# A change to a kernel

A Trainium2 kernel in raw Bass. Each change is traced through the code before it is run; then its result is given, and at the end why.

## The inputs

From the reference program:

~~~python
D_MODEL = 1024
BATCH = 1
SEQ = 512
DEPTH = 2
HEAD_DIM = 64
GRID_W = 64
MEM_LEN = 256
Q_BLOCK = 128
ROPE_THETA = 10000.0
EPS = 1e-6
NEG = -1e30
A_HEADS = 8
A_KV_HEADS = 2
B_HEADS = 8
B_KV_HEADS = 2
B_WINDOW = 128
C_HEADS = 8
C_Q_RANK = 256
C_KV_RANK = 128
C_NOPE = 64
C_ROPE = 32
C_V = 64
D_HEADS = 8
D_WIN_R = 8
D_WIN_C = 16
X_HEADS = 4
X_HEAD_DIM = 128
D_FF = -(-8 * D_MODEL // (3 * 256)) * 256
AB_SIZES = (A_HEADS * HEAD_DIM, A_KV_HEADS * HEAD_DIM, A_KV_HEADS * HEAD_DIM,
            B_HEADS * HEAD_DIM, B_KV_HEADS * HEAD_DIM, B_KV_HEADS * HEAD_DIM)
CD_SIZES = (C_Q_RANK, C_KV_RANK, C_ROPE,
            D_HEADS * HEAD_DIM, D_HEADS * HEAD_DIM, D_HEADS * HEAD_DIM)
IN_AB = sum(AB_SIZES)
IN_CD = sum(CD_SIZES)
MIX_AB = (A_HEADS + B_HEADS) * HEAD_DIM
MIX_CD = C_HEADS * C_V + D_HEADS * HEAD_DIM
DEPTH_2 = 1
N_BRANCH = 3
MIX_W = D_MODEL // 2
RWKV_HEAD = 64
RWKV_HEADS = MIX_W // RWKV_HEAD
RWKV_DECAY_RANK = 64
RWKV_A_RANK = 64
RWKV_G_RANK = 128
def setup_inputs(seed=0):
    out = dict(first_inputs(seed))
    for name, value in second_inputs(seed + 1).items():
        if name != "x":
            out[name + "_2"] = value
    return out
def setup_inputs(seed=0):
    import zlib
    import numpy as np
    out = dict(_drawn_inputs(seed))
    spreads = {}
    factors = {'g_mix': 2.736,
     'g_qa': 8.0,
     'g_ka': 8.0,
     'sink_b': 8.0,
     'g_cq': 8.0,
     'g_ckv': 5.859,
     'rpb_d': 4.681,
     'g_xq': 4.938,
     'g_mem': 3.441,
     'norm_mix_2': 3.113,
     'rw_w_up_2': 3.531,
     'rw_a0_2': 5.598,
     'rw_k_k_2': 64.0,
     'rw_k_a_2': 8.0,
     'rw_ln_w_2': 42.718,
     'rw_ln_b_2': 45.898,
     's5_a_re_2': 64.0,
     's5_a_im_2': 38.792,
     's5_b_re_2': 55.264,
     's5_b_im_2': 55.472,
     's5_c_re_2': 55.024,
     's5_c_im_2': 55.2,
     's5_log_step_2': 40.088,
     's5_b_glu_2': 64.0,
     'gla_norm_2': 7.718,
     'norm_mem_2': 8.0,
     'norm_xattn_2': 8.0,
     'norm_ffn_2': 17.846,
     'ffn_conv_b_2': 18.183,
     'norm_final_2': 7.995}
    for name, (base, spread) in spreads.items():
        noise = np.random.default_rng([zlib.crc32(name.encode()), seed]).standard_normal(out[name].shape)
        drawn = base * np.exp(spread * noise) if base else spread * noise
        out[name] = __import__('jax').numpy.asarray(drawn.astype(out[name].dtype))
    for name, factor in factors.items():
        out[name] = (out[name] * factor).astype(out[name].dtype)
    return out
~~~

## The kernel

This version passes the check below. Parts that the changes do not touch are left out, as marked.

~~~python
from contextlib import ExitStack
from dataclasses import dataclass
from typing import Any, Callable
import numpy as np
import concourse.bass as bass
from concourse import mybir
ALU = mybir.AluOpType
ACT = mybir.ActivationFunctionType
AX = mybir.AxisListType
F32 = mybir.dt.float32
P = 128
S = 512
# ... lines 13 to 19 left out
CH = 64
# ... lines 21 to 24 left out
UNIT_BLOCKS = 8
RING = 5
# ... lines 27 to 32 left out
def pack_columns(w, cols):
    w = np.concatenate([w, np.zeros((w.shape[0], 1), w.dtype)], axis=1)
    out = []
    for c in np.asarray(cols).reshape(-1, P):
        out.append(w[:, c].reshape(-1, P, P))
    return np.concatenate(out)
# ... lines 39 to 44 stand in the diff
        self.parts, self.blocks = [], 0
    def put(self, blocks):
        self.parts.append(blocks)
        self.blocks += len(blocks)
    def align(self, n):
        pad = -self.blocks % n
        if pad:
            self.put(np.zeros((pad, P, P), np.float32))
    def units(self):
# ... lines 54 to 57 left out
def seq(a, n):
    return np.arange(a, a + n)
def padded(index, width):
    out = np.full(width, -1)
    out[:len(index)] = index
    return out
def mla_tile(nope, rope):
    return np.concatenate([padded(nope, 64), padded(rope[:16], 32), padded(rope[16:], 32)])
# ... lines 66 to 77 left out
    for part in (b[:4, :k], b[:4, k:], b[4:]):
# ... lines 79 to 90 left out
def put_first_block(w, a):
    m = a['w_in_ab'][0]
    pairs = head_pairs(64, 4)
    w.put(pack_columns(m, np.concatenate([pairs, seq(512, 128), 768 + pairs, seq(1280, 128)])))
    w.align(2)
    w.put(pack_rows(m[:, np.concatenate([seq(640, 128), seq(1408, 128)])]))
    w.align(UNIT_BLOCKS)
    w.put(pack_down(a['w_out_ab'][0][np.concatenate([pairs, 512 + pairs])]))
    put_cross(w, a['w_xq'][0], a['w_xkv'][0], a['w_xo'][0])
    put_ffn(w, a['w_gate_up'][0], a['w_down'][0])
# ... lines 101 to 114 stand in the diff
    w.put(pack_down(a['w_out_cd'][0]))
    put_cross(w, a['w_xq'][1], a['w_xkv'][1], a['w_xo'][1])
# ... lines 117 to 129 left out
    up = np.concatenate([a['gla_gk_up_2'][0], np.zeros((16, 256), np.float32)])
# ... lines 131 to 153 left out
    for part in parts:
# ... lines 155 to 167 left out
    at, out = 0, {}
# ... lines 169 to 208 left out
    at, out = 0, {}
# ... lines 210 to 247 left out
class Signal:
    def __init__(self, sem):
        self.sem, self.total, self.base = sem, 0, 0
    def up(self, n=1):
        self.total += n
        return self.sem, n
    def at(self, n):
        return self.sem, self.base + n
    def now(self):
        return self.sem, self.total
SIGNALS = ['loaded', 'projected', 'freed', 'squared', 'summed', 'rooted', 'copied', 'normed', 'rotated',
# ... lines 259 to 266 left out
           'r_t', 'r_tok', 'r_tt', 'r_turned', 'r_u', 'r_u0', 'r_u0p', 'r_vb', 'r_w',
           'r_wp',
           'w_sum', 'w_p', 'w_p1', 'w_u', 'w_c', 'w_c11', 't_sum', 'd_x', 'd_freed', 's5_bt', 'conv_gate', 'conv_up',
# ... lines 270 to 272 left out
           'w_s2', 'w_s4', 'g_fin', 'x_sum', 'x_ln', 'x_root', 'prescaled', 'g_upd', 'g_st', 'g_y', 'g_add', 'g_sq', 'g_sum', 'g_ms', 'g_ln', 'g_root', 'g_gate']
SHARED = {'x_scaled': 'biasin0', 'x_kept': 'biasin1', 'x_back': 'biasin2', 'l_p': 'r_A', 'l_out': 'r_Bt', 'l_copy': 'r_G', 'c_sq': 'r_K', 'c_sum': 'r_O', 'c_ln': 'r_T', 'c_root': 'r_Tt',
# ... lines 275 to 281 stand in the diff
    while due:
        first = min(due, key=lambda d: (d[0], d[1]))
        first[0] = next(first[2], None)
        if first[0] is None:
            due.remove(first)
class S5Tables:
    LEVELS = 7
    def __init__(self, net):
        p = net.place
        self.net, self.s = net, net.s
        self.bb, self.tmp = p('s5_bbar', [P, 3, S], 82), p('s5_tmp', [P, 2, 1024], 88)
        self.er, self.ei = p('s5_er', [P, 16, P], 96), p('s5_ei', [P, 16, P], 104)
        self.bt, self.ca, self.direct = p('s5_bt', [P, 4, S], 112), p('s5_ca', [P, 3, S], 120), p('s5_direct', [P, 4, 32], 126)
        self.big = p('s5_big', [P, 4, S], 128)
        self.fac, self.small = p('s5_fac', [P, 5, 16], 140), p('s5_small', [P, 48], 140.375)
        self.init, self.end, self.turn = (p(n, [P, 2, 16], 140.625 + 0.125 * i) for i, n in enumerate(('s5_init', 's5_end', 's5_turn')))
        self.work, self.next = p('s5_work', [P, 12, 16], 81), p('s5_square', [P, 3, 16], 81.75)
    def loads(self, sync):
        for dst, src in ((self.small[:, :], self.net.s5_small_d), (self.big[:, :, :], self.net.s5_big_d)):
            sync.dma_start(dst, src).then_inc(*self.s['s5_loaded'].up(16))
    def act(self, act):
# ... lines 303 to 309 left out
        act.wait_ge(*s['copied'].at(1))
        act.activation(f[:, 0, :], t, ACT.Exp).then_inc(*s['act'].up())
        yield
        act.wait_ge(*s['copied'].at(2))
# ... lines 314 to 318 left out
        for _ in range(8):
            yield
        for j in range(5):
            act.wait_ge(*s['turned'].at(j + 1))
            out = self.bt[:, j, :] if j < 4 else self.direct[:, :, :].rearrange("p a b -> p (a b)")
            act.activation(out, self.net.ps[:, 5 - 4 * (j % 2), 0:S if j < 4 else P], ACT.Copy).then_inc(*s['s5_bt'].up())
# ... lines 325 to 333 left out
        s, ps = self.s, self.net.ps
# ... lines 335 to 342 left out
    def dve(self, dve):
        s, n = self.s, 16
        two_pi = 2.0 * np.pi
        hi = 6.28125
        mid = float(np.float32(two_pi - hi) // 2.0 ** -20 * 2.0 ** -20)
        lo = float(two_pi - hi - mid)
        magic = 12582912.0
        ar, ai, _ = (self.small[:, n * j:n * (j + 1)] for j in range(3))
# ... lines 351 to 355 left out
        tt = lambda o, a, b, op: step(dve.tensor_tensor(o, a, b, op))
        ts = lambda o, a, x, y, p, q: step(dve.tensor_scalar(o, a, x, y, p, q))
# ... lines 358 to 362 left out
        dve.tensor_tensor(t, dt, ar, ALU.mult).then_inc(*s['copied'].up())
# ... lines 364 to 369 left out
        dve.tensor_scalar(r, r, 3.1415925, -3.1415925, ALU.min, ALU.max).then_inc(*s['copied'].up())
# ... lines 371 to 393 left out
        part = lambda v: v.rearrange("p (g c) -> p g c", g=n)
# ... lines 395 to 405 left out
        sq = self.next
        dve.tensor_tensor(sq[:, 0, :], cos, cos, ALU.mult).then_inc(*s['vec'].up())
        dve.tensor_tensor(sq[:, 1, :], sin, sin, ALU.mult).then_inc(*s['vec'].up())
        dve.tensor_tensor(mag, mag, mag, ALU.mult).then_inc(*s['vec'].up())
        step(dve.tensor_tensor(sq[:, 2, :], cos, sin, ALU.mult))
        dve.tensor_tensor(pr, sq[:, 0, :], sq[:, 1, :], ALU.subtract).then_inc(*s['vec'].up())
# ... lines 412 to 427 left out
                dve.tensor_scalar(self.ca[:, 1, :], self.ca[:, 0, :], -1.0, None, ALU.mult).then_inc(*s['vec'].up())
            yield
        sq = self.next
# ... lines 431 to 436 left out
            dve.tensor_tensor(new_re, re, c, ALU.mult).then_inc(*s['vec'].up())
            step(dve.tensor_tensor(x, im, d, ALU.mult))
            dve.tensor_tensor(new_re, new_re, x, ALU.subtract).then_inc(*s['vec'].up())
            if k == 6:
                yield
            dve.tensor_tensor(new_im, re, d, ALU.mult).then_inc(*s['vec'].up())
            step(dve.tensor_tensor(y, im, c, ALU.mult))
            step(dve.tensor_tensor(new_im, new_im, y, ALU.add))
            dve.tensor_tensor(sq[:, 0, :], pr, pr, ALU.mult).then_inc(*s['vec'].up())
            dve.tensor_tensor(sq[:, 1, :], pi, pi, ALU.mult).then_inc(*s['vec'].up())
            step(dve.tensor_tensor(sq[:, 2, :], pr, pi, ALU.mult))
            dve.tensor_tensor(pr, sq[:, 0, :], sq[:, 1, :], ALU.subtract).then_inc(*s['vec'].up())
# ... lines 449 to 451 left out
class PairBuffers:
    def __init__(self, net):
        spots = [32, 34, 36, 38, 42, 44, 46, 48, 132, 134, 136]
        t = [net.place(f'pair{j}', [P, S], kb) for j, kb in enumerate(spots)]
        self.cum = self.T = t[0]
        self.dif = self.Tt = t[1]
        self.e1 = self.mt = t[2]
        self.e0 = self.A = t[3]
        self.ei = self.G = t[4]
        self.kk = self.Bt = t[5]
        self.sq = t[6]
        self.O = [t[6], t[10]]
        self.kp = self.K = t[7]
        self.u = self.mv = t[8]
        self.ms = self.lt = t[9]
        self.atok = net.place('pair_atok', [P, 4, P], 138)
# ... lines 468 to 470 left out
class Down:
    PAIRS = DT // 2
    def __init__(self, net, top, bottom, kb, gain=None, second=None, banks=None, heads=None, ready=None, ends=False):
        p, tag, half = net.place, net.names, top.shape[1]
        net.names += 1
        self.net, self.s, self.top, self.bottom, self.gain, self.second = net, net.s, top, bottom, gain, second
        self.banks, self.heads, self.ready = banks, heads, ready
        self.w_ahead, self.t_ahead = 1 if banks or heads or ready else 0, 1 if banks else 0
        self.filled, self.ends, self.x_ready = 0, ends, None
        self.chunks = [slice(k, min(k + 4, half)) for k in range(0, half, 4)]
        self.ts, self.sums = p(f'hid_sums{tag}', [P, 3, half, 256], kb[0]), p(f'd_sums{tag}', [P, 2, 4, S], kb[1])
        self.u, self.v = p(f'd_u2{tag}', [P, 256], kb[2]), p(f'd_u3{tag}', [P, 256], kb[2] + 1)
        self.xsq = p(f'd_xsq{tag}', [P, 2, S], kb[3])
        self.last_sums = p(f'd_last{tag}', [P, 4, S], kb[4]) if ends else None
        net.align(UNIT_BLOCKS)
        self.first = net.block_at // UNIT_BLOCKS
    def done(self, q, n):
        return (len(self.chunks) + 3) * q + len(self.chunks) - 1 + n
# ... lines 489 to 501 left out
        net, lo = self.net, slice(0, 256)
        if step == 1:
            net.await_units(pe, self.first, 0)
        top, _ = net.pair_units(self.first, 0)
# ... lines 506 to 515 left out
        net, s, ts, sums, first, n_chunks = self.net, self.s, self.ts, self.sums, self.first, len(self.chunks)
        top_x, bottom_x = self.top, self.bottom
        lo, hi = slice(0, 256), slice(256, 512)
# ... lines 519 to 568 left out
        net.block_at = (first + 2 * n_chunks * self.PAIRS) * UNIT_BLOCKS
        net.unit = first + 2 * n_chunks * self.PAIRS - 1
    LAST_AT = {1: (4, 0), 6: (4, 1), 7: (5, 0), 2: (6, 0), 4: (6, 1), 5: (1, 0), 3: (7, 0)}
    def last_region(self, name):
        bank, j = self.LAST_AT[name]
        return self.net.ps[:, bank, 256 * j:256 * j + 256]
    def last_pair_pe(self, pe, banks):
        net, s, ts, first, chunks = self.net, self.s, self.ts, self.first, self.chunks
        lo, hi, q, ones, ps = slice(0, 256), slice(256, 512), self.PAIRS - 1, net.c('ones'), net.ps
        base, ends = q * len(chunks), len(chunks) - 1
        block_of = lambda w, k: w[:, k * P:(k + 1) * P]
# ... lines 580 to 613 left out
    def last_pair_dve(self, dve, banks, gain, ms, w):
        net, s, u, v, done, q = self.net, self.s, self.u, self.v, self.done, self.PAIRS - 1
        lo, hi, m, at = slice(0, 256), slice(256, 512), 2 * self.PAIRS - 2, self.last_region
        def add(t, part, y, signal='vec'):
# ... lines 618 to 624 left out
            dve.tensor_scalar(ms[:, part], net.ps[:, banks[n], part], 1.0 / D, EPS, ALU.mult, ALU.add).then_inc(*s['vec'].up())
# ... lines 626 to 629 left out
        dve.tensor_copy(u[:, :], at(1)).then_inc(*s['vec'].up())
        add(m, lo, at(1))
        dve.wait_ge(*s['vec'].now())
        dve.tensor_tensor(u[:, :], u[:, :], at(6), ALU.add).then_inc(*s['vec'].up())
# ... lines 634 to 636 left out
        dve.tensor_tensor(v[:, :], u[:, :], at(7), ALU.add).then_inc(*s['vec'].up())
# ... lines 638 to 665 left out
        net = self.net
# ... lines 667 to 669 left out
        net, s, m = self.net, self.s, DT - 2
        lo, hi = slice(0, 256), slice(256, 512)
# ... lines 672 to 690 left out
    def weight_sums(self, dve, g):
        net, s, n_chunks = self.net, self.s, len(self.chunks)
        if 2 <= g < n_chunks * self.PAIRS - self.ends:
            q, c = divmod(g - 2, n_chunks)
            dve.wait_ge(*s['w_p'].at(self.done(q, 4) if c == n_chunks - 1 else self.done(q, 0) - (n_chunks - 2) + c))
        net.await_units(dve, self.first, g)
        top, bottom = net.pair_units(self.first, g)
        c = self.chunks[g % n_chunks]
        net.sum_weights(dve, top, bottom, self.sums_of(g), c.stop - c.start, s['w_sum'])
    def rhs_sums(self, dve, c):
        k, x, y, ts, lo, hi = self.chunks[c], self.top, self.bottom, self.ts, slice(0, 256), slice(256, 512)
        self.net.sum_rhs(dve, [x[:, k, lo], x[:, k, hi], y[:, k, lo], y[:, k, hi]],
                         [x[:, k, hi], ts[:, 0, k, :], ts[:, 1, k, :], ts[:, 2, k, :]], self.s['t_sum'])
    def dve(self, dve, between=None):
        net, s, n_chunks = self.net, self.s, len(self.chunks)
        u, v, xsq, region, done = self.u, self.v, self.xsq, self.region, self.done
        lo, hi = slice(0, 256), slice(256, 512)
# ... lines 708 to 718 left out
        def combine(q):
# ... lines 720 to 724 left out
            dve.wait_ge(*s['w_p'].at(done(q, 1)))
            dve.tensor_copy(u[:, :], region(q, 0)).then_inc(*s['vec'].up())
# ... lines 727 to 730 left out
            dve.tensor_tensor(u[:, :], u[:, :], region(q, 1), ALU.add).then_inc(*s['vec'].up())
            dve.wait_ge(*s['w_p'].at(done(q, 2)))
            dve.wait_ge(*s['vec'].now())
            dve.tensor_tensor(v[:, :], u[:, :], region(q, 2), ALU.add).then_inc(*s['vec'].up())
# ... lines 735 to 740 left out
            dve.wait_ge(*s['w_p'].at(done(q, 3)))
# ... lines 742 to 744 left out
            dve.wait_ge(*s['w_p'].at(done(q, 4)))
            xt = net.x[:, m, hi]
            dve.tensor_tensor(xt, xt, region(q, 6), ALU.add).then_inc(*s['d_freed'].up())
# ... lines 748 to 760 left out
                    dve.tensor_scalar(net.root[:, :], net.sumsq[:, :], self.second(0), None, ALU.mult).then_inc(*s['vec'].up())
# ... lines 762 to 771 left out
    def act(self, act, between=None):
        net, s = self.net, self.s
        for m in range(DT):
# ... lines 775 to 778 left out
            act.wait_ge(*s['d_freed'].at(m // 2 + 1))
# ... lines 780 to 782 left out
            act.activation(self.xsq[:, m % 2, :] if m else net.sumsq[:, :], net.x[:, m, :],
# ... lines 784 to 789 stand in the diff
        self.net, self.s, self.ps = net, net.s, net.ps
        self.ys, self.low, self.merged, self.sg, self.tmp, self.g = ys, low, merged, sg, tmp, g
        self.gate_rw, self.y_rw = gate_rw, y_rw
        self.s1, self.s2, self.s3 = (t[:, :] for t in sums)
        self.pairs, self.units = self.BOTH + self.GATES, []
        self.items = ([('pair', p) for p in range(self.BOTH)] + [('rest', 0)] + [('g', i) for i in range(4)]
                      + [('pair', p) for p in range(self.BOTH, self.pairs)] + [('last', i) for i in range(DT)])
    def gates_until(self, kind):
        return self.BOTH + 4 if kind == 'g' else self.pairs + 4
# ... lines 799 to 825 left out
    def branch_pe(self, pe, b, due):
        s, net = self.s, self.net
        side = net.contract_steps(pe, self.ps[:, 6, :], net.tiles(self.ys[b // DT]), s['f_branch'])
# ... lines 829 to 835 left out
    def pair_pe(self, pe, p, due):
        s, net = self.s, self.net
        steps, late, own = due
        both = p < self.BOTH
        yield steps[0]
        net.align(UNIT_BLOCKS)
        unit = net.block_at // UNIT_BLOCKS
        self.units.append(unit)
        t_of = lambda j, k: net.h_sums[:, j, k, :] if j else net.h[:, k, 256:512]
        side = net.two_steps(pe, p, unit, [self.s1, self.s2, self.s3, self.s2], t_of, (5, 7), 2 if late else 0)
# ... lines 846 to 863 left out
    def pe(self, pe):
        s, net = self.s, self.net
        for (kind, i), due in zip(self.items, self.due):
# ... lines 867 to 870 left out
            elif kind == 'g':
                yield due[0]
                if i == 0:
                    pe.wait_ge(*s['w_c11'].at(self.BOTH))
                if i < 2:
                    pe.wait_ge(*s['w_c'].at(2 * self.BOTH))
# ... lines 877 to 879 left out
            else:
                if i == 0:
                    self.last_unit = net.block_at // UNIT_BLOCKS
                side = net.contract_steps(pe, self.ps[:, self.last_bank(i), :], net.tiles(self.y_rw), s['f_branch'])
# ... lines 884 to 897 left out
    def act(self, act):
        s = self.s
        for (kind, i), due in zip(self.items, self.due):
            if kind == 'pair':
                steps, out = due[0], self.target(i)
# ... lines 903 to 929 left out
    def pair_sums(self, dve, p, part):
        s, net = self.s, self.net
        u = self.units[p]
        top, bottom = net.ring[:, u % RING, :], net.ring[:, (u + 1) % RING, :]
        a11, a12, a21, a22 = top[:, 0:512], top[:, 512:1024], bottom[:, 0:512], bottom[:, 512:1024]
# ... lines 935 to 939 left out
            dve.tensor_tensor(self.s1, a21, a22, ALU.add).then_inc(*s['vec'].up())
            self.s1_made = s['vec'].now()
            dve.tensor_tensor(self.s3, a11, a21, ALU.subtract).then_inc(*s['vec'].up())
# ... lines 943 to 946 left out
            dve.tensor_tensor(self.s2, self.s1, a11, ALU.subtract).then_inc(*s['w_s2'].up())
        else:
            dve.wait_ge(*s['w_s2'].at(p + 1))
            dve.tensor_tensor(self.s2, a12, self.s2, ALU.subtract).then_inc(*s['w_s4'].up())
    def dve(self, dve):
        s, ps, lo, hi = self.s, self.ps, slice(0, 256), slice(256, 512)
        yield 1
        for part in range(2):
# ... lines 955 to 965 left out
                dve.tensor_copy(a_hi, ps[:, 5, lo]).then_inc(*s['vec'].up())
                dve.wait_ge(*s['vec'].now())
                dve.tensor_tensor(a_hi, a_hi, ps[:, 5, hi], ALU.add).then_inc(*s['w_u'].up())
# ... lines 969 to 977 left out
                dve.tensor_tensor(b_hi, a_hi, ps[:, 7, lo], ALU.add).then_inc(*s['w_u'].up())
                dve.wait_ge(*s['w_u'].at(3 * i + 2))
                dve.tensor_tensor(b_hi, b_hi, ps[:, 7, hi], ALU.add).then_inc(*s['w_u'].up())
# ... lines 981 to 986 left out
                dve.tensor_tensor(b_lo, a_hi, ps[:, 7, lo], ALU.add).then_inc(*s['w_c'].up())
                dve.wait_ge(*s['w_c'].at(2 * i + 1))
                dve.tensor_tensor(a_hi, a_hi, ps[:, 7, hi], ALU.add).then_inc(*s['w_c'].up())
# ... lines 990 to 1006 left out
    def __init__(self, net, early, late):
        self.net, self.s, self.base = net, net.s, net.s['v_out'].total
        self.early, self.late = ([(net.s['v_p'].at(n), *c) for n, *c in copies] for copies in (early, late))
# ... lines 1010 to 1019 left out
    def done(self, late):
        return self.s['v_out'].sem, self.base + len(self.early) + (len(self.late) if late else 0)
# ... lines 1022 to 1039 left out
    def __init__(self, nc):
        self.nc = nc
# ... lines 1042 to 1055 left out
class Net:
# ... lines 1057 to 1092 left out
    def c(self, name):
        a, n = self.ccol[name]
        return self.cst[:, a:a + n]
# ... lines 1096 to 1110 left out
    def align(self, n):
        self.block_at = -(-self.block_at // n) * n
    def next_block(self, pe, n=1):
        u, j = divmod(self.block_at, UNIT_BLOCKS)
        if u != self.unit:
            pe.wait_ge(self.arrived[u % RING], 16 * (u // RING + 1))
            self.unit = u
        self.block_at += n
        return self.ring[:, u % RING, j * P:(j + n) * P]
    def release(self, mm):
        if self.s['used'].total < self.unit:
            mm.then_inc(*self.s['used'].up(self.unit - self.s['used'].total))
    unit = stage = 0 - 1
    def contract(self, pe, out, rhs, signal, deferred=False, ready='prepared'):
        for k, r in enumerate(rhs):
            if deferred:
                pe.wait_ge(*self.s[ready].at(k + 1))
            w = self.next_block(pe)
            mm = pe.matmul(out, w, r, start=(k == 0), stop=(k == len(rhs) - 1))
            if k == len(rhs) - 1:
                mm.then_inc(*signal.up())
            else:
                self.release(mm)
# ... lines 1134 to 1609 left out
    def sum_rhs(self, dve, b, t, signals):
        s = self.s
        b11, b12, b21, b22 = b
        t1, t2, t3, t4 = t
        for out, x, y in ((t1, b12, b11), (t2, b22, t1), (t4, b21, t2), (t3, t2, b11)):
            if out is not t1 and out is not t3:
                dve.wait_ge(*signals.now())
            dve.tensor_tensor(out, x, y, ALU.subtract).then_inc(*signals.up())
# ... lines 1618 to 1755 left out
    def combine_first(self, dve, i, p1, u, v, c22, bank=None):
        s, ps = self.s, self.ps
        b = pair_bank(i) if bank is None else bank
        dve.wait_ge(*s['w_p'].at(7 * i + (2 if i else 3)))
        dve.wait_ge(*s['w_p1'].at(i + 1))
        dve.tensor_tensor(u, p1, ps[:, b + 1, 0:256], ALU.add).then_inc(*s['w_u'].up())
        dve.wait_ge(*s['w_p'].at(7 * i + (3 if i else 4)))
        dve.wait_ge(*s['w_u'].at(3 * i + 1))
        dve.tensor_tensor(v, u, ps[:, b + 2, 0:256], ALU.add).then_inc(*s['w_u'].up())
        dve.wait_ge(*s['w_p'].at(7 * i + (4 if i else 5)))
        dve.wait_ge(*s['w_u'].at(3 * i + 2))
        dve.tensor_tensor(c22, v, ps[:, b + 3, 0:256], ALU.add).then_inc(*s['w_u'].up())
# ... lines 1768 to 1773 left out
    def combine_last(self, dve, i, u, c21, c12, bank=None):
        s, ps = self.s, self.ps
        b = pair_bank(i) if bank is None else bank
        dve.wait_ge(*s['w_p'].at(7 * i + 6))
        dve.tensor_tensor(c21, u, ps[:, b + 2, 0:256], ALU.add).then_inc(*s['w_c'].up())
        dve.wait_ge(*s['w_p'].at(7 * i + 7))
        dve.tensor_tensor(c12, u, ps[:, b + 3, 0:256], ALU.add).then_inc(*s['w_c'].up())
# ... lines 1781 to 1911 left out
    def tiles(self, buf, n=None, first=0):
        return [buf[:, i, :] for i in range(first, n or buf.shape[1])]
    def heads_opening(self, q, k, v, groups):
# ... lines 1915 to 1920 left out
        tiles = [(self.v('g_qa'), 0, q[:, i, :]) for i in range(4)] + [(self.v('g_ka'), 0, k[:, 0, :])]
        tiles += [(None, 2, q[:, 4 + i, :]) for i in range(4)] + [(None, 2, k[:, 1, :])]
        n, heads, opening = len(tiles), 5, 2
        hn = self.tiles(self.h)
        base = lambda m: nrm[:, m % 3, :] if m < heads else raw[:, m % 3, :]
# ... lines 1926 to 1935 left out
        with stage as block:
            @block.tensor
            def _(pe):
                def sums(m):
# ... lines 1940 to 1956 left out
                for e in range(DT):
# ... lines 1958 to 1963 left out
                    for t in range(4):
                        mm = pe.matmul(v_half(t), hn[e][:, t * P:(t + 1) * P], block_, start=(e == 0 and t % 2 == 0), stop=(e == DT - 1),
                                       skip_group_check=True)
# ... lines 1967 to 2013 left out
            def _(dve):
                def finish(m):
                    _, r, dst = tiles[m]
# ... lines 2017 to 2021 left out
                    dve.tensor_tensor(t1[:, :], base(m), rope[:, r, :], ALU.mult).then_inc(*s['vec'].up())
                    dve.tensor_tensor(t2[:, :], swapped[:, m % 3, :], rope[:, r + 1, :], ALU.mult).then_inc(*s['vec'].up())
                    dve.wait_ge(*s['vec'].now())
                    dve.tensor_tensor(dst, t1[:, :], t2[:, :], ALU.add).then_inc(*s['mixed'].up())
                def open_tile(m):
                    dve.wait_ge(*s['projected'].at(m + 1))
                    dve.tensor_tensor(raw[:, m % 3, :], ps[:, m % 2, :], self.root[:, :], ALU.mult).then_inc(*s['opened'].up())
                dve.wait_ge(*s['vec_in'].at(16))
# ... lines 2030 to 2050 left out
            def _(sync):
                sync.dma_start(self.x[:, 0, :], self.x_d[:, 0, :]).then_inc(*s['x_in0'].up(16))
                sync.dma_start(self.vec[:, :], self.vec_d).then_inc(*s['vec_in'].up(16))
# ... lines 2054 to 2058 left out
                sync.dma_start(self.cst[:, 0:first], self.const_d[:, 0:first]).then_inc(*s['const_in'].up(16))
                self.prefetch(sync, 2)
                for i in range(4):
                    sync.dma_start(rope[:, i, :], self.rope_d[i]).then_inc(*s['ropes_in'].up(16))
# ... lines 2063 to 2084 left out
    def mixer_cd(self, down):
        p = self.place
        q, k, v = p('q_c', [P, 8, S], 0), p('k_c', [P, 8, S], 48), p('v_c', [P, 4, S], 40)
        qd, kd, vd = p('q_d', [P, 4, S], 16), p('k_d', [P, 4, S], 24), p('v_d', [P, 4, S], 32)
# ... lines 2089 to 2101 left out
    def latent_inputs(self, down, q, k, v, qd, kd, vd, groups):
# ... lines 2103 to 2106 left out
        rope = p('rope_c', [P, 2, S], 132)
        ms, w, c_rs, c_ms = (p(n, [P, S], kb) for n, kb in (('l_mean', 72), ('l_w', 74), ('c_root', 76), ('c_mean', 78)))
# ... lines 2109 to 2115 stand in the diff
        evac = Evacuation(self, vd_out[:2], vd_out[2:])
        evac.turned = s['c_mix'].at(8)
        with stage as block:
            @block.tensor
            def _(pe):
                down.pe(pe)
                for i in range(5):
                    if i >= 2:
                        pe.wait_ge(*s['l_out'].at(i - 1))
                    if i != 3:
                        self.contract(pe, ps[:, i % 2, :], hg, s['l_p'], deferred=i == 0, ready='x_g')
                    else:
                        for _ in self.group_steps(pe, 1, hg, s['l_p']):
# ... lines 2129 to 2172 stand in the diff
                self.align(4)
                at = self.block_at
                for t in (0, 2):
                    self.block_at = at
                    if t:
                        scores()
                    for k, l in enumerate(hn):
                        w = self.next_block(pe, 4)
# ... lines 2181 to 2189 left out
            def _(act):
# ... lines 2191 to 2193 left out
                for i in range(3):
                    act.wait_ge(*s['l_out'].at(i + 1))
                    act.activation(sq[:, i, :], low[:, i, :], ACT.Square).then_inc(*s['c_sq'].up())
                for i, (bank, n, rs) in enumerate(((3, 2, c_rs), (4, 1, k_rs))):
                    act.wait_ge(*s['c_sum'].at(i + 1))
# ... lines 2199 to 2201 left out
                def copied(j):
                    act.wait_ge(*s['l_p'].at(j + 5))
                    act.activation(qk_dst[j], ps[:, j % 2, :], ACT.Copy).then_inc(*s['l_copy'].up())
                copied(1)
                act.wait_ge(*s['kr_sum'].at(1))
# ... lines 2207 to 2214 stand in the diff
                    act.wait_ge(*s['c_raw'].at(i + 1))
# ... lines 2216 to 2223 stand in the diff
                evac.act(act, evac.early)
            @block.vector
            def _(dve):
                down.dve(dve)
                self.root_dve(dve, 2, ms[:, :], w[:, :])
                def unnormed(i, dst):
                    dve.wait_ge(*s['l_p'].at(i + 1))
                    dve.tensor_tensor(dst, ps[:, i % 2, :], self.root[:, :], ALU.mult).then_inc(*s['l_out'].up())
                unnormed(0, low[:, 0, :])
# ... lines 2233 to 2240 stand in the diff
                    dve.tensor_scalar(mean[:, :], ps[:, bank, :], 1.0 / (n * P), EPS, ALU.mult, ALU.add).then_inc(*s['vec'].up())
                    dve.wait_ge(*s['c_root'].at(i + 1))
                    dve.wait_ge(*s['vec'].now())
                    self.refine(dve, rs[:, :], mean[:, :], w[:, :])
                    for j, t in enumerate(tiles):
                        dve.scalar_tensor_tensor(out=t, in0=t, scalar=self.v(gain, j), in1=rs[:, :], op0=ALU.mult,
                                                 op1=ALU.mult).then_inc(*s['c_norm'].up())
                turned = slice(64, P)
# ... lines 2249 to 2251 left out
                dve.wait_ge(*s['kr_rot'].at(1))
# ... lines 2253 to 2258 stand in the diff
                    dve.tensor_tensor(t1[turned, :], q[turned, i, :], rope[turned, 0, :], ALU.mult).then_inc(*s['vec'].up())
# ... lines 2260 to 2263 left out
                for i in range(8):
                    dve.wait_ge(*s['c_k'].at(i + 1))
                    if i == 0:
                        dve.wait_ge(*s['kr_done'].at(1))
# ... lines 2268 to 2274 stand in the diff
                for i in range(2):
# ... lines 2276 to 2305 left out
    def rwkv_gates(self, at):
# ... lines 2307 to 2319 left out
        def act_(act, low, sw, a):
# ... lines 2321 to 2325 left out
            for m in range(8):
# ... lines 2327 to 2331 left out
                act.activation(dst[:, i, :], ps[:, m % 5, :], ACT.Sigmoid, bias=self.v(bias, i)).then_inc(*s['r_ranked'].up())
        return pe_, act_
    def pair_pe(self, pe, i, at, rkv, b, tok, gap):
# ... lines 2335 to 2342 left out
        def turn(bank, src):
            for t in range(4):
                mm = pe.transpose(ps[:, bank, t * P:(t + 1) * P], src[:, t * P:(t + 1) * P], self.c('ident'))
            mm.then_inc(*s['r_turned'].up())
# ... lines 2347 to 2353 left out
        def turn_across(banks, src):
# ... lines 2355 to 2359 left out
            mm.then_inc(*s['r_turned'].up())
# ... lines 2361 to 3004 left out
    def unit_done(self, mm, u):
        if self.s['used'].total < u:
            mm.then_inc(*self.s['used'].up(u - self.s['used'].total))
# ... lines 3008 to 3428 left out
def kernel(**inputs):
# ... lines 3430 to 3433 left out
    dram = {n: nc.dram_tensor(n, a.shape, mybir.dt.from_np(a.dtype), kind="ExternalInput").ap() for n, a in arrays.items()}
    out_d = nc.dram_tensor("out_dram", (P, DT, S), F32, kind="ExternalOutput").ap()
# ... lines 3436 to 3439 left out
~~~

## The check

Each version is built for the chip and then run in the instruction-level simulator with its race detector on. The run must end, and the outputs must be finite and agree with the reference within bounds. A version can fail by a data race, a semaphore race, a deadlock, NaN or inf, wrong values, a read of memory that it has not written, or a refusal by the build. The simulator fills memory that was never written with NaN and refuses most reads of bytes that still belong to an earlier tile.

## Change 1, to the kernel above

~~~diff
--- before.py
+++ after.py
@@ -39,6 +39,9 @@
 def pack_rows(w):
     k, n = w.shape
     return w.reshape(k // P, P, n // P, P).transpose(0, 2, 1, 3).reshape(-1, P, P)
+LATENT_ORDER = ('heads', 0, 1), ('heads', 2, 3), ('keys', 0), ('heads', 4, 5), ('keys', 1), ('heads', 6, 7)
+HEAD_UNITS = 0, 1, 4, 7
+KEY_UNITS = 2, 5
 MIX_ORDER = (0, 1, 2, 3, 4, 5, 6, 7, 8, 9, 12, 13, 10, 11)
 class StreamWriter:
     def __init__(self):
@@ -101,14 +104,18 @@
     m = a['w_in_cd'][0]
     w.put(pack_columns(m, seq(0, 384)))
     w.put(pack_groups(m[:, 384:416]))
-    w.put(pack_columns(m, seq(416, 384)))
+    w.put(pack_columns(m, seq(416, 256)))
     w.put(pack_columns(np.concatenate([np.eye(32, dtype=np.float32)] * 4), mla_tile([], seq(0, 32))))
-    w.put(pack_columns(m, seq(800, 128)))
-    for h in range(8):
-        w.put(pack_columns(a['w_uq'][0], mla_tile(seq(96 * h, 64), seq(96 * h + 64, 32))))
-        w.put(pack_columns(a['w_ukv'][0], padded(seq(128 * h, 64), 128)))
-        w.put(pack_columns(m, seq(928 + 128 * (h // 2), 128))[4 * (h % 2):4 * (h % 2) + 4])
-    w.align(4)
+    w.align(UNIT_BLOCKS)
+    w.put(pack_columns(m, seq(672, 256)))
+    for part in LATENT_ORDER:
+        if part[0] == 'keys':
+            w.put(pack_columns(m, seq(928 + 256 * part[1], 256)))
+        else:
+            for h in part[1:]:
+                w.put(pack_columns(a['w_uq'][0], mla_tile(seq(96 * h, 64), seq(96 * h + 64, 32))))
+                w.put(pack_columns(a['w_ukv'][0], padded(seq(128 * h, 64), 128)))
+            w.align(UNIT_BLOCKS)
     w.put(pack_rows(a['w_ukv'][0][:, np.concatenate([seq(128 * h + 64, 64) for h in range(8)])]))
     w.put(pack_rows(m[:, 1440:1952]))
     w.align(UNIT_BLOCKS)
@@ -275,7 +282,7 @@
           'c_norm': 'r_cum', 'c_q': 'r_dif', 'c_raw': 'r_exp', 'c_rot': 'r_g', 'c_mix': 'r_kk', 'c_k': 'r_ln', 'c_kout': 'r_low',
           'c_v': 'r_masked', 'kr_rot': 'r_ms', 'kr_done': 'r_mv', 'kr_sum': 'r_wp', 'kr_raw': 'r_sum', 'rope_in': 'r_mvp',
           'm_acc': 'r_O', 'm_read': 'r_T', 'y_sum': 'r_r', 'y_ms': 'r_rank', 'y_ln': 'r_ranked', 'y_root': 'r_root', 's5_u': 'r_scored', 'used_gain': 'r_sq', 'x_in0': 'r_sum', 'x_in1': 'r_t', 'x_in2': 'r_tok', 'x_in3': 'r_tt', 'x_in4': 'r_wp',
-          'vec_in': 'r_turned', 'const_in': 'r_u', 'ropes_in': 'r_u0', 'opened': 'r_u0p', 'v_out': 'r_vb', 'c_v_out': 'r_w'}
+          'vec_in': 'r_turned', 'const_in': 'r_u', 'ropes_in': 'r_u0', 'opened': 'r_u0p', 'v_out': 'r_vb', 'c_v_out': 'r_w', 'p_sum': 'conv_up'}
 def weave(*programs):
     due = [[next(p, None), n, p] for n, p in enumerate(programs)]
     due = [d for d in due if d[0] is not None]
@@ -784,6 +791,109 @@
                            ACT.Square).then_inc(*s['resid_squared'].up())
             if self.gain:
                 act.activation(net.h[:, m, :], net.x[:, m, :], ACT.Copy, scale=self.gain(m)).then_inc(*s['x_g'].up())
+class TilePairs:
+    def __init__(self, net, tiles, ts, sums, u, v, p1, banks, dst):
+        self.net, self.s, self.ps = net, net.s, net.ps
+        self.tiles, self.ts, self.u, self.v, self.p1 = tiles, ts, u, v, p1
+        self.s1, self.s2, self.s3 = sums
+        self.banks, self.dst, self.units, self.made = banks, dst, {}, 0
+        self.lo, self.hi = slice(0, 256), slice(256, 512)
+    def begin(self):
+        self.made = self.s['w_p'].total - self.s['w_p'].base
+    def done(self, i, n):
+        return self.s['w_p'].at(self.made + 7 * i + n)
+    def steps(self, pe, i, unit, t_ready=None, marks=None):
+        s, net, ps, lo, hi = self.s, self.net, self.ps, self.lo, self.hi
+        self.units[i], released = unit, {0: unit} if marks is None else marks
+        top, bottom = net.ring[:, unit % RING, :], net.ring[:, (unit + 1) % RING, :]
+        block_of = lambda w, k: w[:, k * P:(k + 1) * P]
+        a, b = self.banks(i)
+        sk = lambda t: (lambda k: block_of(t, k))
+        tk = lambda j: (lambda k: self.ts[:, j, k, :])
+        products = ((a, lo, sk(top), lambda k: self.tiles[k][:, lo]), (a, hi, sk(self.s2), tk(1)),
+                    (b, lo, sk(self.s3), tk(2)), (b, hi, sk(self.s1), tk(0)),
+                    (a, lo, lambda k: block_of(top, 4 + k), lambda k: self.tiles[4 + k][:, lo]),
+                    (b, lo, lambda k: block_of(bottom, 4 + k), tk(3)),
+                    (b, hi, sk(self.s2), lambda k: self.tiles[4 + k][:, hi]))
+        for u in (unit, unit + 1):
+            pe.wait_ge(net.arrived[u % RING], 16 * (u // RING + 1))
+        for n, (bank, part, w, x) in enumerate(products):
+            if n == 0 and i:
+                pe.wait_ge(*s['w_c11'].at(i))
+            if n == 1:
+                pe.wait_ge(*s['w_s2'].at(i + 1))
+                if t_ready:
+                    pe.wait_ge(*t_ready)
+            if n == 2 and i:
+                pe.wait_ge(*s['w_c'].at(2 * i))
+            if n == 4:
+                pe.wait_ge(*s['w_u'].at(3 * i + 1))
+            if n == 5:
+                pe.wait_ge(*s['w_u'].at(3 * i + 3))
+            if n == 6:
+                pe.wait_ge(*s['w_s4'].at(i + 1))
+            for k in range(4):
+                mm = pe.matmul(ps[:, bank, part], w(k), x(k), start=n in (0, 2) and k == 0, stop=k == 3, skip_group_check=True)
+                if k == 3:
+                    mm.then_inc(*s['w_p'].up())
+                elif k == 0 and n in released:
+                    net.unit_done(mm, released[n])
+                elif n == 6 and k == 1:
+                    net.unit_done(mm, unit + 2)
+                if k == 3 and n == 6:
+                    net.block_at, net.unit = (unit + 2) * UNIT_BLOCKS, unit + 1
+                if k % 2:
+                    yield
+    def weight_sums(self, dve, i, part):
+        s, net, unit = self.s, self.net, self.units[i]
+        top, bottom = net.ring[:, unit % RING, :], net.ring[:, (unit + 1) % RING, :]
+        a11, a12, a21, a22 = top[:, 0:512], top[:, 512:1024], bottom[:, 0:512], bottom[:, 512:1024]
+        if part == 0:
+            for u in (unit, unit + 1):
+                dve.wait_ge(net.arrived[u % RING], 16 * (u // RING + 1))
+            if i:
+                dve.wait_ge(*self.done(i - 1, 4))
+                dve.wait_ge(*s['w_s4'].at(i))
+            dve.tensor_tensor(self.s1, a21, a22, ALU.add).then_inc(*s['vec'].up())
+            self.s1_made = s['vec'].now()
+            dve.tensor_tensor(self.s3, a11, a21, ALU.subtract).then_inc(*s['vec'].up())
+        elif part == 1:
+            if i:
+                dve.wait_ge(*self.done(i - 1, 7))
+            dve.wait_ge(*self.s1_made)
+            dve.tensor_tensor(self.s2, self.s1, a11, ALU.subtract).then_inc(*s['w_s2'].up())
+        else:
+            dve.wait_ge(*s['w_s2'].at(i + 1))
+            dve.wait_ge(*self.done(i, 2))
+            dve.tensor_tensor(self.s2, a12, self.s2, ALU.subtract).then_inc(*s['w_s4'].up())
+    def act_first(self, act, i):
+        act.wait_ge(*self.done(i, 2))
+        if i:
+            act.wait_ge(*self.s['w_u'].at(3 * i - 2))
+        act.activation(self.p1, self.ps[:, self.banks(i)[0], self.lo], ACT.Copy).then_inc(*self.s['w_p1'].up())
+    def act_last(self, act, i):
+        act.wait_ge(*self.done(i, 5))
+        act.activation(self.dst(i)[0], self.ps[:, self.banks(i)[0], self.lo], ACT.Copy).then_inc(*self.s['w_c11'].up())
+    def combine_first(self, dve, i):
+        s, ps, (a, b), lo, hi = self.s, self.ps, self.banks(i), self.lo, self.hi
+        dve.wait_ge(*s['w_p1'].at(i + 1))
+        dve.wait_ge(*self.done(i, 2))
+        if i:
+            dve.wait_ge(*s['w_c'].at(2 * i))
+        dve.tensor_tensor(self.u, self.p1, ps[:, a, hi], ALU.add).then_inc(*s['w_u'].up())
+    def combine_second(self, dve, i):
+        s, ps, b, lo, hi = self.s, self.ps, self.banks(i)[1], self.lo, self.hi
+        dve.wait_ge(*self.done(i, 4))
+        dve.wait_ge(*s['w_u'].at(3 * i + 1))
+        dve.tensor_tensor(self.v, self.u, ps[:, b, lo], ALU.add).then_inc(*s['w_u'].up())
+        dve.wait_ge(*s['w_u'].at(3 * i + 2))
+        dve.tensor_tensor(self.dst(i)[3], self.v, ps[:, b, hi], ALU.add).then_inc(*s['w_u'].up())
+    def combine_last(self, dve, i):
+        s, ps, b, lo, hi = self.s, self.ps, self.banks(i)[1], self.lo, self.hi
+        _, c12, c21, _ = self.dst(i)
+        dve.wait_ge(*self.done(i, 7))
+        dve.tensor_tensor(c21, self.u, ps[:, b, lo], ALU.add).then_inc(*s['w_c'].up())
+        dve.tensor_tensor(c12, self.u, ps[:, b, hi], ALU.add).then_inc(*s['w_c'].up())
 class MergeFill:
     BOTH, GATES = DT, DT // 2
     def __init__(self, net, ys, low, merged, sg, tmp, g, gate_rw, y_rw, sums):
@@ -2109,7 +2219,12 @@
         k_rs, k_ms, kraw = (p(n, [P, S], kb) for n, kb in (('k_root', 80), ('k_mean', 82), ('kr_raw', 84)))
         kparts = p('kr_parts', [P, S], 88)
         low_t, hg, hn = self.tiles(low), self.tiles(self.h), self.tiles(h)
-        qk_dst = self.tiles(qd) + self.tiles(kd)
+        qk_dst, lo, hi = self.tiles(qd) + self.tiles(kd), slice(0, 256), slice(256, 512)
+        ts = p('h_sums_c', [P, 4, 4, 256], 32)
+        u2, u3, p1 = (p(n, [P, 256], 90 + j)[:, :] for j, n in enumerate(('d_u2_c', 'd_u3_c', 'd_p1_c')))
+        sums = [p(n, [P, S], 136 + 2 * j)[:, :] for j, n in enumerate(('d_s1_c', 'd_s2_c', 'd_s3_c'))]
+        pairs = TilePairs(self, hn, ts, sums, u2, u3, p1, lambda i: (0, 1),
+                          lambda i: [t[:, part] for t in qk_dst[2 * i + 2:2 * i + 4] for part in (lo, hi)])
         kbank = lambda i: 7 if i % 2 else 2
         stage = self.phase()
         vd_out = [(t + 1, ('act', 'dve')[t % 2], vd[:, t, :], ps[:, 4 + t, :]) for t in range(4)]
@@ -2129,44 +2244,51 @@
                             pass
                     if i == 0:
                         self.root_pe(pe, 2)
-                for i in range(1, 4):
-                    pe.wait_ge(*(s['l_out'].at(i + 3) if i < 3 else s['l_copy'].at(1)))
-                    self.contract(pe, ps[:, i % 2, :], hn, s['l_p'], deferred=i == 1)
-                    if i == 1:
-                        pe.wait_ge(*s['d_freed'].at(4))
-                        for j in range(2):
-                            pe.wait_ge(*s['c_sq'].at(j + 1))
-                            mm = pe.matmul(ps[:, 3, :], self.c('ones'), sq[:, j, :], start=(j == 0), stop=(j == 1))
-                        mm.then_inc(*s['c_sum'].up())
-                        pe.wait_ge(*s['c_sq'].at(3))
-                        pe.matmul(ps[:, 4, :], self.c('ones'), sq[:, 2, :], start=True, stop=True).then_inc(*s['c_sum'].up())
-                    if i == 2:
-                        self.contract(pe, ps[:, 6, :], [kparts[:, :]], s['kr_sum'])
-                for i in range(8):
+                pe.wait_ge(*s['l_out'].at(4))
+                self.contract(pe, ps[:, 1, :], hn, s['l_p'], deferred=True)
+                pe.wait_ge(*s['d_freed'].at(4))
+                for j in range(2):
+                    pe.wait_ge(*s['c_sq'].at(j + 1))
+                    mm = pe.matmul(ps[:, 3, :], self.c('ones'), sq[:, j, :], start=(j == 0), stop=(j == 1))
+                mm.then_inc(*s['c_sum'].up())
+                pe.wait_ge(*s['c_sq'].at(3))
+                pe.matmul(ps[:, 4, :], self.c('ones'), sq[:, 2, :], start=True, stop=True).then_inc(*s['c_sum'].up())
+                self.contract(pe, ps[:, 6, :], [kparts[:, :]], s['kr_sum'])
+                self.align(UNIT_BLOCKS)
+                pairs.begin()
+                pe.wait_ge(*s['l_out'].at(5))
+                pe.wait_ge(*s['l_copy'].at(1))
+                for _ in pairs.steps(pe, 0, self.block_at // UNIT_BLOCKS, s['p_sum'].at(4)):
+                    pass
+                first = self.block_at // UNIT_BLOCKS
+                def head(i):
+                    self.block_at = (first + HEAD_UNITS[i // 2]) * UNIT_BLOCKS + 3 * (i % 2)
                     if i == 0:
                         pe.wait_ge(*s['c_norm'].at(3))
                     if i == 1:
                         pe.wait_ge(*s['kr_rot'].at(1))
                     if i >= 2:
                         pe.wait_ge(*s['c_raw'].at(i - 1))
-                    self.contract(pe, ps[:, 5 + i % 2, :], low_t[0:2], s['c_q'])
+                    for j in range(2):
+                        mm = pe.matmul(ps[:, 5 + i % 2, :], self.next_block(pe), low_t[j], start=(j == 0), stop=(j == 1))
+                    mm.then_inc(*s['c_q'].up())
                     if i >= 2:
                         pe.wait_ge(*s['c_kout'].at(i - 1))
-                    self.contract(pe, ps[:, kbank(i), :], low_t[2:3], s['c_k'])
-                    j = i // 2
-                    if i % 2 == 0:
-                        pe.wait_ge(*s['l_copy'].at(j + 2))
-                    for n in range(4):
-                        e = 4 * (i % 2) + n
-                        mm = pe.matmul(ps[:, j % 2, :], self.next_block(pe), hn[e], start=(e == 0), stop=(e == 7))
-                        if e == 7:
-                            mm.then_inc(*s['l_p'].up())
-                        else:
-                            self.release(mm)
+                    pe.matmul(ps[:, kbank(i), :], self.next_block(pe), low_t[2], start=True, stop=True).then_inc(*s['c_k'].up())
+                for j, (unit, counts, marks) in enumerate(((KEY_UNITS[0], (3, 3, 3, 5), {2: first + 1, 5: first + 2}),
+                                                           (KEY_UNITS[1], (4, 3, 4, 3), {3: first + 5}))):
+                    side = pairs.steps(pe, j + 1, first + unit, marks=marks)
+                    for i, count in enumerate(counts):
+                        head(4 * j + i)
+                        for _ in range(count):
+                            next(side)
+                    next(side, None)
+                self.block_at = (first + 8) * UNIT_BLOCKS
                 def scores():
                     pe.wait_ge(*s['c_v_out'].at(4))
                     self.open_scores(pe, groups, 2)
-                pe.wait_ge(*s['l_copy'].at(7))
+                pe.wait_ge(*s['w_c11'].at(3))
+                pe.wait_ge(*s['w_c'].at(6))
                 pe.wait_ge(*s['c_kout'].at(8))
                 self.contract_tokens(pe, [ps[:, b, :] for b in range(4)], [[low[:, 2, t * P:(t + 1) * P] for t in range(4)]], 4, s['c_v'])
                 pe.wait_ge(*s['c_raw'].at(8))
@@ -2207,8 +2329,8 @@
                 act.activation(kraw[:, :], ps[:, 6, :], ACT.Copy).then_inc(*s['kr_raw'].up())
                 act.wait_ge(*s['kr_raw'].at(1))
                 self.swap_halves(act, kraw[:, :], k_swapped[:, :], 64).then_inc(*s['kr_rot'].up())
-                copied(2)
-                copied(3)
+                pairs.act_first(act, 0)
+                pairs.act_last(act, 0)
                 for i in range(8):
                     act.wait_ge(*s['c_q'].at(i + 1))
                     act.activation(q[:, i, :], ps[:, 5 + i % 2, :], ACT.Copy).then_inc(*s['c_raw'].up())
@@ -2216,8 +2338,10 @@
                     if i >= 3:
                         act.wait_ge(*s['c_mix'].at(i - 2))
                     self.swap_halves(act, q[:, i, :], swapped[:, i % 3, :], 64).then_inc(*s['c_rot'].up())
-                    if i % 2:
-                        copied(4 + i // 2)
+                    if i in (1, 4):
+                        pairs.act_first(act, 1 + i // 4)
+                    if i in (3, 6):
+                        pairs.act_last(act, 1 + i // 4)
                 for t in range(4):
                     act.wait_ge(*s['c_v'].at(t + 1))
                     act.activation(v[:, t, :], ps[:, t, :], ACT.Copy).then_inc(*s['c_v_out'].up())
@@ -2233,8 +2357,13 @@
                 self.scale_tiles(dve, self.tiles(self.x), lambda i: self.v('g_mix', DT + i), hn, self.root[:, :])
                 unnormed(1, low[:, 1, :])
                 unnormed(2, low[:, 2, :])
+                dve.wait_ge(*s['prepared'].now())
+                self.sum_rhs(dve, [h[:, k:k + 4, part] for k in (0, 4) for part in (lo, hi)],
+                             [ts[:, j, :, :] for j in range(4)], s['p_sum'])
                 unnormed(3, kparts[:, :])
                 unnormed(4, qd[:, 0, :])
+                pairs.weight_sums(dve, 0, 0)
+                pairs.weight_sums(dve, 0, 1)
                 for i, (bank, n, rs, mean, tiles, gain) in enumerate(((3, 2, c_rs, c_ms, low_t[0:2], 'g_cq'),
                                                                       (4, 1, k_rs, k_ms, low_t[2:3], 'g_ckv'))):
                     dve.wait_ge(*s['c_ln'].at(i + 1))
@@ -2253,6 +2382,12 @@
                 dve.tensor_tensor(t2[turned, :], k_swapped[turned, :], rope[turned, 1, :], ALU.mult).then_inc(*s['vec'].up())
                 dve.wait_ge(*s['vec'].now())
                 dve.tensor_tensor(kr[turned, :], kr[turned, :], t2[turned, :], ALU.add).then_inc(*s['kr_done'].up())
+                pairs.combine_first(dve, 0)
+                pairs.weight_sums(dve, 0, 2)
+                pairs.combine_second(dve, 0)
+                pairs.weight_sums(dve, 1, 0)
+                pairs.combine_last(dve, 0)
+                pairs.weight_sums(dve, 1, 1)
                 def finish(i):
                     dve.wait_ge(*s['c_raw'].at(i + 1))
                     dve.wait_ge(*(s['c_mix'].at(i) if i else s['kr_done'].at(1)))
@@ -2268,7 +2403,17 @@
                     dve.tensor_tensor(k[:, i, :], ps[:, kbank(i), :], kr[:, :], ALU.add).then_inc(*s['c_kout'].up())
                     if i:
                         finish(i - 1)
+                    if i in (1, 4):
+                        pairs.combine_first(dve, 1 + i // 4)
+                        pairs.weight_sums(dve, 1 + i // 4, 2)
+                    if i in (2, 6):
+                        pairs.combine_second(dve, 1 + i // 4)
+                    if i == 3:
+                        pairs.weight_sums(dve, 2, 0)
+                        pairs.combine_last(dve, 1)
+                        pairs.weight_sums(dve, 2, 1)
                 finish(7)
+                pairs.combine_last(dve, 2)
                 evac.dve(dve, evac.early)
             @block.sync
             def _(sync):
~~~

### Trace

1. The hunks, in order.
   - `LATENT_ORDER`, `HEAD_UNITS` and `KEY_UNITS` are new.
   - The stream is repacked: the identity block comes after `seq(416, 256)`, then an align, a column pair, and units of heads and keys.
   - `p_sum` is aliased to `conv_up`.
   - `TilePairs` computes two output tiles by seven half-size products.
   - `latent_inputs` gains `ts` (32 to 48 KB), `u2`, `u3`, `p1` (90 to 93) and `sums` (136 to 142), and uses banks 0 and 1.
   - The PE, ACT and DVE programs are rewired onto `w_p`, `w_p1`, `w_u`, `w_c`, `w_c11`, `w_s2`, `w_s4`.

2. Stream against reader. PE takes tiles 0 to 2, the group, qd0, qd1, then the identity block by `contract(... [kparts[:, :]], s['kr_sum'])`. The writer puts 384 columns, groups, 256 columns, identity: same order. Both sides align to 8, and the pair fills units U and U+1. With first = U+2, heads 0,1 take 6 blocks padded to unit first+0 and heads 2,3 take first+1. Keys 0 take first+2 and 3, heads 4,5 first+4, keys 1 first+5 and 6, heads 6,7 first+7. This equals `HEAD_UNITS` and `KEY_UNITS`. A head is two `w_uq` blocks and one `w_ukv` block, so offset `3 * (i % 2)` is right, and `(first + 8)` is where the rows start.

3. Is the algebra right? `sum_rhs` gives t1=B12-B11, t2=B22-t1, t4=B21-t2, t3=t2-B11=B22-B12. Weights: s1=A21+A22, s2=s1-A11, s3=A11-A21, s4=A12-s2.
   - Bank 0 low holds A11·B11 and later adds A12·B21: c11.
   - u = P1 + s2·t2, and v = u + s3·t3.
   - c22 = v + s1·t1, c21 = u + s3·t3 + A22·t4, c12 = u + s1·t1 + s4·B22.
   - These are the Winograd forms. `dst(i)` lists c11, c12, c21, c22 over tiles 2i+2 and 2i+3: qd2,3, then kd0,1, then kd2,3.

4. Accumulation flags. Starts fall at n=0 and n=2 only. The Trainium skill's PSUM page says a first matmul clears the bits of the whole 2 KiB bank. So n=1 and n=3, without start, overwrite the high half, while n=4, 5 and 6 add to their own halves. No second start falls in either bank inside one pair, so no sum is lost.

5. Banks 0 and 1 between engines. Pair 0 first waits `l_out.at(5)` and `l_copy.at(1)`, so qd0 and qd1 have been read out.
   - ACT reads bank 0 after product 2. DVE reads it after `w_p1`. PE returns at n=4 after `w_u.at(3*i+1)`.
   - `act_last` reads it after product 5, and the next n=0 waits `w_c11.at(i)`.
   - Bank 1 is read after product 4, n=5 waits `w_u.at(3*i+3)`, and the next n=2 waits `w_c.at(2*i)`.
   - `contract_tokens` into banks 0 to 3 waits `w_c11.at(3)`, `w_c.at(6)`, `c_kout.at(8)`. The removed `l_copy` waits are thereby replaced.

6. Scratch reuse.
   - s1 and s3 are rewritten after `done(i - 1, 4)`, s2 after `done(i - 1, 7)`, and s4 replaces s2 after `done(i, 2)`.
   - p1 is rewritten after `w_u.at(3*i-2)`: 1 for i=1, 4 for i=2, exactly the previous reader.
   - u is rewritten after `w_c.at(2*i)`. v's read in `combine_last` does not exist, and u's write was already awaited by DVE in `combine_second`.
   - s3 has its own `vec` increment, while `s1_made` was taken before it. Can PE read s3 early? s2 follows it in the strict FIFO DVE queue, and PE waits for `w_s2`. The skill's DVE page says the next op does not start until the pipe empties, but calls that no visibility fence in itself. The intervening s2, whose completion PE awaits, covers s3.

7. `ts` covers `v_d` (32 to 40) and `v_c` (40 to 48). `v` is written after `c_v`, which PE raises only after `w_c.at(6)`, hence after product 7 of pair 2. `vd` comes later still. `sum_rhs` itself waits `prepared.now()` and follows `unnormed(2)`, that is `l_p` 3, behind all of `down.pe` on the PE. Tiles in lines 2103 to 2106 are not printed, so their addresses stay unknown.

8. Yields. Each pair yields twice per product: 14. Counts 3+3+3+5 and 4+3+4+3 are 14 each. Pair 1's mark at n=2 comes after head 1 (used first+1), and at n=5 after head 3 (first+2). Then n=6 sets first+4. Pair 2's mark at n=3 follows head 5 (first+5), and n=6 sets first+7. No unit is released with a reader outstanding. DVE's weight reads end before `w_s4`, which n=6 awaits.

9. Ring of 5: if unit u loads once used reaches u-4 (prefetch is not printed), is there a cycle? `weight_sums(1, 0)` needs first+3, so used first-1. Pair 0's n=6 gives first and needs only earlier DVE work (`w_u` 3, `w_s4` 1). `weight_sums(2, 0)` needs first+6, so used first+2, given at pair 1's n=5. That waits `w_u` 6, issued at DVE i=2, before i=3. No cycle.

10. Cross-engine order, by hand.
    - Pair 0: DVE norms need `c_sum` and `kr_rot`, both issued before the pair. `combine_first(0)` then frees n=4.
    - Pair 1: `act_first(1)` at ACT i=1 needs product 2, which follows head 1. PE's n=4 after head 2 needs `w_u` 4 at DVE i=1. n=5 after head 3 needs 6 at DVE i=2, whose `c_k` 3 is head 2.
    - Pair 2: n=1 needs `w_s2` 3 at DVE i=3, whose last need is product 7 of pair 1. n=5, after head 6, needs `w_u` 9 at DVE i=6, whose `c_k` 7 is head 6, already issued. `act_last(2)` at ACT i=6 needs n=4 only. Head 7 asks `c_raw` 6 and `c_kout` 6, free. It drains.

11. Names and counts. PE is traced first, so `units` and `made` exist before ACT and DVE use them. `made` excludes Down's `w_p` increments. Printed Down code raises `vec`, `d_freed` and `w_p`, not `w_u` or `w_c`. The operands (one PSUM input per DVE op, fp32) are legal.

12. Forecast: the orders close. The riskiest new access is `ts` over `v_c` and `v_d`, closed by `pe.wait_ge(*s['w_c'].at(6))` before `contract_tokens`. What remains is unseen placement around 90 to 93 and 136 to 142 KB. A pass is expected.

Verdict before the run: it passes the check (chance of passing: 83 in 100).

### Result

The version passed the check. It also gave the right result on a Trainium2 chip.

## Why change 1 passed

A near version failed with a data race:

~~~text
PsumBankConflict: PSUM bank conflict (core 0): Activation READ(ps) and the earlier PE WRITE(ps) both use PSUM bank 0, partitions 0-31, and nothing orders them: the earlier instruction is PE instruction #1734 and engine Activation is only synchronized with PE instructions through #1730.
Prior Instruction I-4850 :  PE Matmult out=[dt.float32@ps_set+256:[[4096, 128], [1, 256]]] in=[dt.float32@h_sums_c_4384_set+1792:[[4096, 128], [1, 256]], dt.float32@d_s2_c_4389_set+384:[[512, 128], [1, 128]]] start_tensor_calc=False stop_tensor_calc=True tile_size=(128, 128) tile_position=(0, 0)  update:S[w_p]++1
[cut]
~~~

From that version to this one:

~~~diff
--- before.py
+++ after.py
@@ -868,5 +868,5 @@
             dve.tensor_tensor(self.s2, a12, self.s2, ALU.subtract).then_inc(*s['w_s4'].up())
     def act_first(self, act, i):
-        act.wait_ge(*self.done(i, 1))
+        act.wait_ge(*self.done(i, 2))
         if i:
             act.wait_ge(*self.s['w_u'].at(3 * i - 2))
~~~

The tightest place is bank 0, which PE fills in halves and from which ACT drains one half. Product n=0 writes the low half, n=1 the high half, and ACT then copies the low half to `p1`. PE issues n=1 directly after n=0 and waits there only on `w_s2` and `t_ready`, never on this ACT copy. ACT must therefore outwait the second product, and `act.wait_ge(*self.done(i, 2))` does that. PE does not return to the bank until n=4, behind `w_u.at(3*i+1)`, which DVE raises only after `w_p1`.

The near version waited on `self.done(i, 1)`. Its message names the pair of engines and the bank. The PE write goes to `ps_set+256`, with right side `h_sums_c` at 1792 = 1·1024 + 3·256 and weights `d_s2_c` at 384 = 3·128: the last of the four matmuls of n=1. ACT was synchronized only through #1730, four instructions before #1734, so through n=0.

The rule is the PSUM skill page's: two engines may not use one bank and quadrant at once, disjoint columns included. The checker enforces it. The near version on the chip: not run.

The trace in hindsight. The forecast was right. Step 5 decided it: "ACT reads bank 0 after product 2", with n=4 behind `w_u.at(3*i+1)`; it named the order but did not quote `done(i, 2)`, and step 12 ranked `ts` as the riskier place.

Step 11 is false in "Printed Down code raises `vec`, `d_freed` and `w_p`": the printed Down lines only wait on `w_p`, and they also raise `resid_squared` and `x_g` and pass `t_sum` and `w_sum` to the sum routines. Its "`made` excludes Down's `w_p` increments" is also wrong as worded: `made` holds the `w_p` increments counted before `begin()`, and `done`, by adding it, counts past them.

Step 9 assumed the unprinted prefetch rule, and step 7 could not see the tiles of lines 2103 to 2106. The pass settles those doubts, and the unseen placement of step 12, for the simulator; the chip gave a right result too.

To carry over. When products of one PE sequence fill different halves of a PSUM bank, check that a reader of one half waits for the last product issued to that bank before PE waits for that reader, not merely for the product it reads.
